# A change to a kernel

A Trainium2 kernel in raw Bass. Each change is traced through the code before it is run; then its result is given, and at the end why.

## The inputs

From the reference program:

~~~python
D_MODEL = 1024
BATCH = 1
SEQ = 256
DEPTH = 2
N_MIXERS = 2
N_POOL_GROUPS = 4
POOL_GROUP = D_MODEL // N_POOL_GROUPS
POOL_WINDOWS = (2, 4, 8, 16)
N_HEADS = 16
QK_NOPE = 64
QK_ROPE = 32
V_HEAD = 64
Q_LORA = D_MODEL // 4
KV_LORA = D_MODEL // 8
ROPE_THETA = 10000.0
D_FF = 11 * D_MODEL // 4
Q_BLOCK = 128
EPS = 1e-6
N_MOD = 9
N_POOL_LAYERS = (DEPTH + 1) // 2
N_MLA_LAYERS = DEPTH // 2
ATTN_SCALE = (QK_NOPE + QK_ROPE) ** -0.5
DEPTH_2 = 1
N_HEADS_A = 8
N_KV_HEADS_A = 2
HEAD_DIM_A = 64
IDX_HEADS = 8
IDX_DIM = 64
TOPK_MAX = 256
CONV_CH = 512
CONV_WIDTH = 31
N_MEM = 256
MEM_HEADS = 4
MEM_HEAD_DIM = 128
N_BRANCHES = 3
N_GROUPS = 4
EXPERTS_PER_GROUP = 8
N_EXPERTS = N_GROUPS * EXPERTS_PER_GROUP
TOP_K_INNER = 2
D_FF_EXPERT = 256
IN_COLS = sum(SPLIT_SIZES)
_drawn_inputs = setup_inputs
def setup_inputs(seed=0):
    out = dict(first_inputs(seed))
    for name, value in second_inputs(seed + 1).items():
        if name != "x":
            out[name + "_2"] = value
    return out
def setup_inputs(seed=0):
    import zlib
    import numpy as np
    out = dict(_drawn_inputs(seed))
    spreads = {}
    factors = {'pool_b': 2.883,
     'mla_q_norm': 4.269,
     'g_mix_2': 3.305,
     'b_gate_2': 8.0,
     'g_qa_2': 8.0,
     'g_ka_2': 8.0,
     'g_idx_k_2': 5.437,
     'conv_b_2': 8.0,
     'ln_g_2': 15.05,
     'ln_b_2': 37.712,
     'g_mem_2': 8.0,
     'g_qm_2': 8.0,
     'g_km_2': 8.0,
     'b_rg_2': 64.0,
     'b_re_2': 58.167,
     'g_ffn_2': 7.681}
    for name, (base, spread) in spreads.items():
        noise = np.random.default_rng([zlib.crc32(name.encode()), seed]).standard_normal(out[name].shape)
        drawn = base * np.exp(spread * noise) if base else spread * noise
        out[name] = __import__('jax').numpy.asarray(drawn.astype(out[name].dtype))
    for name, factor in factors.items():
        out[name] = (out[name] * factor).astype(out[name].dtype)
    return out
~~~

## The kernel

This version passes the check below. Parts that the changes do not touch are left out, as marked.

~~~python
from contextlib import ExitStack
import numpy as np
import concourse.bass as bass
from concourse import mybir
F32 = mybir.dt.float32
F32R = mybir.dt.float32r
I32 = mybir.dt.int32
AF = mybir.ActivationFunctionType
ALU = mybir.AluOpType
AX_X = mybir.AxisListType.X
P = 128
T = 2
S = 256
D = 1024
# ... lines 15 to 29 left out
CONVW = 31
# ... lines 31 to 46 left out
    def put(self, *name):
        self.n += 1
        if name:
            self.same(*name)
        return 1
# ... lines 52 to 71 left out
        self.later, self.rate, self.after = Later(), 1.5, None
        self.holder = {}
    def wait_ge(self, sem, value):
        if value > self.top.get(sem.name, 0):
            self.e.wait_ge(sem, value)
            self.top[sem.name] = value
    def own(self):
        self.wait_ge(self.sem, self.values.n)
# ... lines 80 to 82 left out
        if bank in self.holder:
# ... lines 84 to 176 left out
def build(nc, I, out_ap):
    ctx = ExitStack()
    with ctx:
# ... lines 180 to 183 left out
        pe_done, act_done, dve_done = sem("pe_done"), sem("act_done"), sem("dve_done")
        tp, ta, tv = Values(), Values(), Values()
        PS = ctx.enter_context(nc.psum_tensor("banks", [P, 8, 512], F32))
        PB = [PS[:, i, :] for i in range(8)]
# ... lines 188 to 190 left out
        ident = sb("ident", [P, P])
# ... lines 192 to 195 left out
        G = [Gs[:, i, :] for i in range(3)]
# ... lines 197 to 202 left out
        full = sb("full", [P, 2, 512])
# ... lines 204 to 207 left out
        st = sb("st", [P, 278])
# ... lines 209 to 221 left out
        def ypsum2(t):
            return PS[:, 2 * t:2 * t + 2, :].rearrange("p a b -> p (a b)")
# ... lines 224 to 236 left out
        xn = Arena()(T, D)
        xf = xn.rearrange("p a b -> p (a b)")
        XN_END = T * D
        dgx = [xn[:, 0, t * P:(t + 1) * P] for t in range(T)]
# ... lines 241 to 245 left out
        stk0, stk1, stk2 = G[2][0:8, 256:384], G[2][0:96, 0:128], G[2][0:48, 128:256]
# ... lines 247 to 258 left out
        rc = A(4, S)
        pbb, psr = A(256), A(256)
        psb = A(D)
        mrow = xn
        A = Arena(XN_END)
        lat = xf[:, 0:832].rearrange("p (a b) -> p a b", b=416)
        qr = A(T, 1536)
        kr = A(T, 1536)
        vr = A(T, 1024)
        cqT = xf[:, 1024:1536].rearrange("p (a b) -> p a b", b=S)
        ckT = xf[:, 1536:1792]
        ropeC = A(2, T, 16)
        qk = [wide_bufs[0], wide_bufs[1]]
        pr4 = [wide_bufs[2], A(512)]
        tmp4 = [full[:, 0, :], full[:, 1, :]]
        pT4 = [G[0][:, 0:512], G[0][:, 512:1024]]
        krv = kr.rearrange("p t (h d) -> p t h d", d=96)
        qrv = qr.rearrange("p t (h d) -> p t h d", d=96)
        A = Arena(XN_END)
        QK = A(T, 19, 64)
        V = A(T, 128)
        QM_AT = A.at
        QM = A(T, 4, 128)
        wi = A(T, 8)
        gqk = A(3, 64)
        gqm = A(2, 128)
        rp32 = A(2, T, 32)
        cw = A(4, CONVW)
        uT = A(4, 286)
        mask = A(T, S)
        score = A(T, S)
        pr6 = [wide_bufs[2], adab[:, :]]
        ga = A(2, T, 512)
        om = xf[:, 0:1024].rearrange("p (t n) -> p t n", t=T)
        ca = xf[:, 1024:2048].rearrange("p (t n) -> p t n", t=T)
        gm = [G[1].rearrange("p (t n) -> p t n", t=T), ca]
        gc = QK.rearrange("p t a b -> p (t a b)")[:, 0:2048].rearrange("p (c t n) -> p c t n", c=2, t=T)
        yc = G[0].rearrange("p (k n) -> p k n", n=S)
        ht = G[2]
        pT6 = [ht[:, 0:512], ht[:, 512:1024]]
# ... lines 299 to 305 stand in the diff
        lg = A(T, 36)
        sm_ = A(T, 128)
        A = Arena(QM_AT)
        wr = A(KD, 36)
        rbias = A(36)
        tie = A(8)
        tri = A(2, P)
        iota = A(P)
        sel = [A(T, P) for _ in range(2)]
        share = [A(8) for _ in range(2)]
        xo = A(T, D)
        gx = xn
        chunks, units, main_chunks = plan(I)
        main_units = sum(2 for c in chunks[:main_chunks] if c[4])
        kv_units = [u for u, un in enumerate(units) if chunks[un[0]][0] == ("kv",)]
        k_end, v_end = kv_units[4], kv_units[7] + 1
        unit_of = {}
        for u, (m, h, kk, n) in enumerate(units):
            unit_of[m, h] = u
        ring = [sem(f"ring{i}") for i in range(NRAW)]
        ada_ring = [sem(f"ada_ring{i}") for i in range(NADA)]
        landed, fills = [], [0] * NRAW
        for m, c in enumerate(chunks):
            fills[m % NRAW] += 16 * len(c[1])
            landed.append(fills[m % NRAW])
        def take_unit(eng, key):
            u = eng.unit_at
            m, h, kk, n = units[u]
            assert chunks[m][0][:len(key)] == key, (chunks[m][0], key)
            assert m == eng.chunk_at, (m, eng.chunk_at, key)
            eng.unit_at += 1
            eng.chunk_at += h
            return u, kk, n
        def take_raw(eng, key):
            m = eng.chunk_at
            k, pieces, kk, n, conv = chunks[m]
            assert k[:len(key)] == key and not conv, (k, key)
            eng.chunk_at += 1
            return m, raw[m % NRAW][:, 0:kk * n].rearrange("p (k n) -> p k n", n=n)
        def stream(sp, lo, hi):
# ... lines 346 to 361 left out
        def split_high(act, upto):
            while may_split(act, upto):
# ... lines 364 to 369 left out
                act.e.activation(uh[r][:, 0:w], raw[m % NRAW][:, h * w:(h + 1) * w], AF.Copy).then_inc(
# ... lines 371 to 419 left out
        def tile_products(pe, u, kk, n, k, t, lhi, llo, ready, banks, s0, s1, cols=None):
# ... lines 421 to 437 left out
        def linear(pe, key, K, lhi, llo, ready, banks, first=True, last=True, mid=None, tiles=T, done=None,
                   by_tile=False, mid_k=None):
# ... lines 440 to 457 left out
        def linear_by_tile(pe, key, held, k0, K, lhi, llo, ready, banks, begin=True, mid=None, done=None,
                           mid_at=None):
# ... lines 460 to 481 left out
        def keep_busy(pe, b, n):
            pe.take(b)
            pe.wait_ge(loaded("ident"), 16)
            pe.wait_ge(loaded("sum4"), 16)
            for _ in range(n):
                pe.e.matmul(PB[b][:, 0:P], ident[:, :], sum4[:, :], start=True, stop=True)
# ... lines 488 to 492 left out
        def ada_parts_pe(pe, a, b):
# ... lines 494 to 496 left out
            pe.wait_ge(loaded("ident"), 16)
            pe.wait_ge(loaded("ada_b"), 16)
            pe.take(b)
            pe.e.matmul(PB[b][0:32, :], ident[0:36, r:r + 1].to_broadcast([36, 32]), adab[0:36, :],
# ... lines 501 to 515 left out
        def ada_copy_act(act, a, b, buf):
            act.wait_ge(pe_done, tp("ada_p", a))
            act.own()
            act.e.activation(buf, PB[b], AF.Copy).then_inc(act_done, ta.put("ada_c", a))
# ... lines 520 to 535 left out
        def ada_end_dve(dve, a, b):
# ... lines 537 to 539 left out
            if kind == 2:
                g = G[s % 3][:, half * 512:half * 512 + 512]
                dve.wait_ge(loaded(f"G{s}"), 16)
# ... lines 543 to 573 left out
        def ada_sums_dve(dve, a):
# ... lines 575 to 593 left out
            dve.wait_ge(loaded("ident"), 16)
            dve.wait_ge(loaded("ada_b"), 16)
            dve.own()
            dve.e.scalar_tensor_tensor(buf[0:36, :], adab[0:36, :], ident[0:36, r:r + 1], buf[0:36, :], ALU.mult,
# ... lines 598 to 629 left out
        def squares_act(act, dst, src, *name, junk=full[:, :, :].rearrange("p a b -> p (a b)")):
            act.own()
            act.e.activation(junk, src, AF.Square, accum_out=dst).then_inc(act_done, ta.put(*name))
        def diag_act(act, q, wait_x, **kw):
            for t in range(T):
                wait_x(t)
                squares_act(act, st[:, 4 + t:5 + t], x[:, t, :], "xsq", q, t, **kw)
            rstd_act(act, ("diag", q), st[:, 4:6], D)
        def diag_dve(dve, q):
# ... lines 639 to 641 left out
            for t in range(T):
                dve.e.tensor_scalar(dgx[t], ident[:, :], st[:, 6 + t:7 + t], None, ALU.mult).then_inc(
                    dve_done, tv.put("dg", q, t))
        def turn_pe(pe, q, K, src, ready, bk=(4, 5, 6, 7), diag=False, last=("tl",), by=None, groups=None):
            ready()
            pe.wait_ge(loaded("ident"), 16)
            for g in range(K // 2) if groups is None else groups:
                b = bk[g % len(bk)]
                pe.take(b)
                for k in range(2):
                    for t in range(T):
# ... lines 653 to 655 left out
                        else:
                            mm = pe.e.transpose(o, src(t, 2 * g + k), ident[:, :])
# ... lines 658 to 662 left out
        def full_parts(g):
            return full[:, g % 2, :].rearrange("p (k n) -> p k n", n=S)
        def plain_act(act, q, K, dst, bk=(4, 5, 6, 7), groups=None):
            for g in range(K // 2) if groups is None else groups:
                act.wait_ge(pe_done, tp("T", q, g))
                act.e.activation(dst[:, 2 * g:2 * g + 2, :], bank_parts(bk[g % len(bk)]), AF.Copy).then_inc(
# ... lines 669 to 675 left out
        def scaled_act(act, q, K, dst, groups=None, ahead=1):
            for g in range(K // 2) if groups is None else groups:
                act.wait_ge(dve_done, tv("tf", q, g))
                act.e.activation(dst[:, 2 * g:2 * g + 2, :], full_parts(g), AF.Copy).then_inc(
# ... lines 680 to 685 left out
        def scaled_dve(dve, q, K, dst_h, dst_l, scale, bias, bk=(4, 5, 6, 7), groups=None, ahead=0):
            for g in range(K // 2) if groups is None else groups:
                dve.wait_ge(pe_done, tp("T", q, g))
                dve.own()
                for k in range(2):
                    tf = dve.e.tensor_scalar(full_parts(g)[:, k, :], bank_parts(bk[g % len(bk)])[:, k, :], scale(2 * g + k),
# ... lines 692 to 703 left out
        def pre_pe(pe, s):
            pe.later.flush()
            if s:
                turn_pe(pe, s, KD, lambda t, k: x[:, t, k * P:(k + 1) * P],
                        lambda: pe.wait_ge(dve_done, tv("dg", s, 1)), bk=turn_banks(s), diag=True, last=("tf",))
# ... lines 709 to 723 left out
        def post_act(act, s, *name):
# ... lines 725 to 727 left out
            squares_act(act, st[:, 4:5], ypsum2(0), "sq", s, 0)
            act.wait_ge(dve_done, tv("mul", s, 1))
            squares_act(act, st[:, 5:6], ypsum2(1), "sq", s, 1)
            rstd_act(act, ("post", s), st[:, 4:6], D)
        def post_dve(dve, s, weight, *name):
            dve.wait_ge(pe_done, tp(*name))
            dve.own()
            dve.e.tensor_tensor(xn[:, 1, :], ypsum2(1), G[s % 3], ALU.mult).then_inc(dve_done, tv.put("mul", s, 1))
            dve.wait_ge(act_done, ta("sq", s, 0))
            dve.e.tensor_tensor(xn[:, 0, :], ypsum2(0), G[s % 3], ALU.mult).then_inc(dve_done, tv.put("mul", s, 0))
            dve.wait_ge(act_done, ta("sq", s, 1))
            update_dve(dve, s, weight)
        def update_dve(dve, s, weight):
            rstd_dve(dve, ("post", s), st[:, 6:8], st[:, 4:6], D, weight)
            dve.own()
            for t in range(T):
                dve.e.scalar_tensor_tensor(x[:, t, :], xn[:, t, :], st[:, 6 + t:7 + t], x[:, t, :], ALU.mult,
                                           ALU.add).then_inc(dve_done, tv.put("x", s, t))
        def modulated(q):
            return lambda k: ab[:, q, 0, k:k + 1], lambda k: ab[:, q, 1, k:k + 1]
        def edge_frees(pe, s):
            for t in range(T):
                for b in YB[t]:
                    pe.frees(b, dve_done, tv, "x", s, t)
        def y_frees(pe, *name):
            for t in range(T):
                for b in YB[t]:
                    pe.frees(b, dve_done, tv, *name)
        y_junk = AR[:, XN_END:XN_END + D]
        EDGE_BANKS = (4, 5, 6, 7)
        def edge_part(t, g):
            return full[:, g // 2, (g % 2) * 256:(g % 2) * 256 + 256].rearrange("p (k n) -> p k n", n=P)
        def edge_columns(buf, t, g):
            return buf[:, 2 * g:2 * g + 2, t * P:(t + 1) * P]
        def edge_turn_pe(pe, q, t):
            pe.wait_ge(dve_done, tv("dg", q, t))
            for g in range(4):
                b = EDGE_BANKS[g]
                pe.take(b)
                for k in (2 * g, 2 * g + 1):
                    mm = pe.e.matmul(PB[b][:, (k % 2) * P:(k % 2 + 1) * P], x[:, t, k * P:(k + 1) * P], dgx[t],
                                     start=True, stop=True)
                mm.then_inc(pe_done, tp.put("T", q, t, g))
                pe.frees(b, dve_done, tv, "tf", q, t, g)
        def edge_ready(pe, q):
            return lambda k, t: pe.wait_ge(dve_done, tv("tl", q, t, k // 2))
        def edge_pe(pe, s, q, key, banks, done):
            keep_busy(pe, EDGE_BANKS[3], 16)
            edge_turn_pe(pe, q, 0)
            linear_by_tile(pe, key, 4, 0, KD, lh, ll, edge_ready(pe, q), banks,
                           mid=lambda: edge_turn_pe(pe, q, 1), mid_at=3, done=done)
        def edge_act(act, s, q, key, silu, more=True):
            def high(t, g):
                act.wait_ge(dve_done, tv("tf", q, t, g))
                act.e.activation(edge_columns(hh, t, g), edge_part(t, g), AF.Copy).then_inc(
                    act_done, ta.put("th", q, t, g))
            def x_root(t):
                rstd_act(act, ("diag", q, t), st[:, 104 + t:105 + t], D, o=2 + t)
# ... lines 786 to 797 stand in the diff
            act.wait_ge(dve_done, tv("x", s, 1))
            squares_act(act, st[:, 105:106], x[:, 1, :], junk=xn[:, 1, :])
            x_root(1)
            for t in range(T):
                for g in range(2 - 2 * t, 4):
                    high(t, g)
                if t == 0 and silu:
                    silu_table_act(act)
            held_act(act, key, 4)
            if more:
                split_high(act, act.unit_at + NUNIT - 2)
        def edge_dve(dve, s, q, key, weight, scale, bias, more=True):
            def scaled(t, g):
                b = EDGE_BANKS[g]
                dve.wait_ge(pe_done, tp("T", q, t, g))
                dve.own()
                for k in (2 * g, 2 * g + 1):
                    dve.e.tensor_scalar(edge_part(t, g)[:, k % 2, :], PB[b][:, (k % 2) * P:(k % 2 + 1) * P], scale(k),
                                        bias(k), ALU.mult, ALU.add).then_inc(dve_done, tv.put())
                tv.same("tf", q, t, g)
            def low(t, g):
                dve.wait_ge(act_done, ta("th", q, t, g))
                dve.e.tensor_tensor(edge_columns(hl, t, g), edge_part(t, g), edge_columns(hh, t, g).bitcast(F32),
                                    ALU.subtract).then_inc(dve_done, tv.put("tl", q, t, g))
            def update(t):
                dve.own()
                dve.e.scalar_tensor_tensor(x[:, t, :], xn[:, t, :], st[:, 102 + t:103 + t], x[:, t, :], ALU.mult,
                                           ALU.add).then_inc(dve_done, tv.put("x", s, t))
            def x_rstd(t):
                rstd_dve(dve, ("diag", q, t), st[:, 106 + t:107 + t], st[:, 104 + t:105 + t], D, o=2 + t)
                dve.own()
# ... lines 829 to 837 stand in the diff
            y_rstd(0)
            update(0)
            y_gain(1)
            x_rstd(0)
            y_rstd(1)
            scaled(0, 0)
            scaled(0, 1)
            low(0, 0)
            update(1)
            low(0, 1)
            scaled(0, 2)
            scaled(0, 3)
            low(0, 2)
            x_rstd(1)
            low(0, 3)
            split_low(dve, dve.unit_at + 3)
            scaled(1, 0)
            scaled(1, 1)
            low(1, 0)
            scaled(1, 2)
            low(1, 1)
            scaled(1, 3)
            low(1, 2)
            low(1, 3)
            held_dve(dve, key, 4)
            if more:
                split_low(dve, dve.unit_at + NUNIT - 2)
        def up_banks(b):
            return AB if b else (YB[0][0], YB[0][1])
        def ffn_pe(pe, q, nb, up, down, ready, between, tail=None, begun=False, edge=False):
            def spread(b):
                pe.wait_ge(dve_done, tv("ug", q, b, 1))
                pe.take(6)
                for f in range(2):
                    for t in range(T):
                        mm = pe.e.transpose(PB[6][:, f * S + t * P:f * S + (t + 1) * P],
                                            ug[b % 2][:, t, f * P:(f + 1) * P], ident[:, :])
                mm.then_inc(pe_done, tp.put("gT", q, b))
                pe.frees(6, dve_done, tv, "gl", q, b)
            def outp(b, mid=None):
# ... lines 878 to 924 left out
        def ffn_act(act, q, nb, up, down, between, tail=None, begun=False, edge=False):
            def spread(b):
# ... lines 927 to 929 left out
                act.e.activation(gT_h[b % 2][:, :, :], PB[6][:, :].rearrange("p (a b) -> p a b", b=S),
                                 AF.Copy).then_inc(act_done, ta.put("gh", q, b))
# ... lines 932 to 1042 left out
        START_BUFS = [full[:, 0, :]] + wide_bufs
        x_junk = AR[:, XN_END + 2 * D:XN_END + 3 * D]
        def start_pe(pe):
            pe.wait_ge(loaded("ident"), 16)
            pe.wait_ge(loaded("c"), 16)
            pe.e.transpose(PB[7][:, 0:8], stk0, ident[0:8, 0:8]).then_inc(pe_done, tp.put("cT"))
            pe.wait_ge(loaded("norm_g"), 16)
            pe.e.transpose(PB[6][:, 0:96], stk1, ident[0:96, 0:96])
# ... lines 1051 to 1055 left out
            def turn(groups):
                turn_pe(pe, 0, KD, lambda t, k: x[:, t, k * P:(k + 1) * P],
                        lambda: pe.wait_ge(dve_done, tv("dg", 0, 1)), diag=True, last=("tf",), groups=groups)
# ... lines 1059 to 1061 left out
            pe.e.transpose(PB[6][:, 128:128 + NSMALL], stk2[0:NSMALL, :], ident[0:NSMALL, 0:NSMALL]).then_inc(
# ... lines 1063 to 1082 left out
        def start_act(act):
            act.wait_ge(pe_done, tp("cT"))
            act.e.activation(sc[:, :], PB[7][:, 0:8], AF.Silu).then_inc(act_done, ta.put("sc"))
            diag_act(act, 0, lambda t: act.wait_ge(loaded(f"x{t}"), 16), junk=x_junk)
# ... lines 1087 to 1104 left out
        def start_dve(dve):
# ... lines 1106 to 1108 left out
            dve.wait_ge(loaded("ident"), 16)
# ... lines 1110 to 1128 left out
        def mem_norm_act(act):
            yield 0.5
            act.wait_ge(loaded("mem"), 16)
            squares_act(act, st[:, 8:9], mrow[:, 0, :], junk=mem_junk)
            yield 0.5
            squares_act(act, st[:, 9:10], mrow[:, 1, :], "memsq", junk=mem_junk)
# ... lines 1135 to 1161 left out
        def kv_pe(pe):
# ... lines 1163 to 1167 left out
            turn_pe(pe, 1, KD, lambda t, k: x[:, t, k * P:(k + 1) * P], lambda: pe.wait_ge(dve_done, tv("dg", 1, 1)),
# ... lines 1169 to 1177 left out
        def kv_act(act):
# ... lines 1179 to 1183 left out
            for t in range(T):
                act.e.activation(KM[:, t, :], PB[4 + t], AF.Copy).then_inc(act_done, ta.put("k", t))
# ... lines 1186 to 1191 left out
            for g in range(4):
                act.wait_ge(pe_done, tp("T", 1, g))
                for k in range(2):
                    kk = 2 * g + k
                    act.e.activation(hp[:, kk, 8:264], bank_parts(g)[:, k, :], AF.Identity, bias=ab[:, 1, 1, kk:kk + 1],
                                     scale=ab[:, 1, 0, kk:kk + 1]).then_inc(act_done, ta.put())
# ... lines 1198 to 1202 left out
        def v_act(act):
            units_act(act, ("kv",), KD)
            act.wait_ge(pe_done, tp("v"))
            for t in range(T):
                act.e.activation(VM[:, t, :], PB[4 + t], AF.Copy).then_inc(act_done, ta.put("v", t))
# ... lines 1208 to 1229 left out
        def pool_pe(pe, m, w):
            pe.wait_ge(dve_done, tv("pb"))
            for g in range(4):
                for t in range(T):
# ... lines 1234 to 1236 left out
                    pe.e.matmul(PB[b][:, (g % 2) * 256:(g % 2) * 256 + 256], ident[0:4, g:g + 1].to_broadcast([4, P]),
# ... lines 1238 to 1295 left out
        class Heads:
            def __init__(self, q, nh, hd, vd, q_row, k_row, kshare, v_row, o_row, scale, pr, pT, weight, masked=False,
# ... lines 1298 to 1301 left out
                self.scale, self.pr, self.pT, self.masked = scale, pr, pT, masked
# ... lines 1303 to 1311 left out
        def heads_pe(pe, A, ready):
            q, hd, vd = A.q, A.hd, A.vd
            def zero(h):
                ready(h)
                pe.take(6)
                for t in range(T if A.fresh(h) else 0):
                    pe.e.transpose(PB[6][0:hd, S + t * P:S + (t + 1) * P], A.k_row(h // A.kshare, t), ident[:, :])
                for t in range(T):
                    mm = pe.e.transpose(PB[6][0:hd, t * P:(t + 1) * P], A.q_row(h, t), ident[:, :])
                mm.then_inc(pe_done, tp.put("qkT", q, h))
                pe.frees(6, act_done, ta, "qk", q, h)
            def one(h):
# ... lines 1324 to 1329 left out
                mm.then_inc(pe_done, tp.put("score", q, h))
# ... lines 1331 to 1334 left out
            def two(h):
# ... lines 1336 to 1338 left out
                for n, (c, t) in enumerate(A.pairs):
                    c0 = A.scores(t).start + c * P
                    mm = pe.e.transpose(PB[7][:, n * P:(n + 1) * P], A.pr[i][:, c0:c0 + P], ident[:, :])
# ... lines 1342 to 1369 left out
        def heads_act(act, A):
            q, hd = A.q, A.hd
            for h in range(A.nh + 3):
                yield A.weight
                if h < A.nh:
                    act.wait_ge(pe_done, tp("qkT", q, h))
                    if h >= 2:
                        act.wait_ge(pe_done, tp("score", q, h - 2))
                    w = 2 * S if A.fresh(h) else S
                    act.e.activation(qk[h % 2][0:hd, 0:w], PB[6][0:hd, 0:w], AF.Copy).then_inc(
                        act_done, ta.put("qk", q, h))
                if 1 <= h <= A.nh:
# ... lines 1382 to 1386 left out
                    for t in range(T):
                        src = full[:, i, A.scores(t)] if A.masked else PB[AB[i]][:, A.scores(t)]
                        scale = A.scale if A.rows is None else A.rows(k)[:, t:t + 1]
                        act.e.activation(A.pr[i][:, A.scores(t)], src, AF.Exp, bias=A.m2[i][:, t:t + 1],
                                         scale=scale, accum_out=A.sums[:, 2 * k + t:2 * k + t + 1]).then_inc(
                            act_done, ta.put())
                    ta.same("exp", q, k)
                if 2 <= h <= A.nh + 1:
# ... lines 1395 to 1399 left out
                    act.e.activation(A.pT[k % 2][:, 0:w], PB[7][:, 0:w], AF.Copy).then_inc(
                        act_done, ta.put("pT", q, k))
            yield 1.2
        def heads_dve(dve, A, extra=None):
            q, vd = A.q, A.vd
            for h in range(A.nh + 3):
                yield A.weight
                if 1 <= h <= A.nh:
# ... lines 1408 to 1410 left out
                    dve.wait_ge(pe_done, tp("score", q, k))
                    if A.masked:
                        dve.own()
                        dve.e.tensor_tensor(full[:, i, P:2 * S], PB[AB[i]][:, P:2 * S], seen(mask), ALU.add).then_inc(
                            dve_done, tv.put("sm", q, k))
                        dve.own()
                        for t in range(T):
                            dve.e.tensor_reduce(A.m2[i][:, t:t + 1], full[:, i, A.scores(t)], AX_X, ALU.max).then_inc(
# ... lines 1419 to 1423 left out
                    if A.rows is None:
                        neg = dve.e.tensor_scalar(A.m2[i], A.m2[i], -A.scale, None, ALU.mult)
# ... lines 1426 to 1442 left out
        MLA = Heads("mla", 16, 96, 64, lambda h, t: qrv[:, t, h, :], lambda h, t: krv[:, t, h, :], 1,
                    lambda c, h: vr[:, c, h * 64:(h + 1) * 64],
                    lambda t: xn[:, t, :].rearrange("p (h d) -> p h d", d=64), 96 ** -0.5, pr4, pT4, 1.6)
# ... lines 1446 to 1452 left out
        def xn_part(t, k):
            return xn[:, t, k * P:(k + 1) * P]
        def mla_pe(pe):
# ... lines 1456 to 1459 left out
            for t in range(T):
                pe.wait_ge(dve_done, tv("lat", t))
                for k in LAT_ORDER:
# ... lines 1463 to 1465 left out
                    mm = pe.e.transpose(PB[b][:, t * P:(t + 1) * P], lat[:, t, k * P:(k + 1) * P],
                                        ident[:, :])
# ... lines 1468 to 1514 left out
        def mla_act(act):
            edge_act(act, 3, 4, ("mi",), silu=False, more=False)
            for t in range(T):
                act.wait_ge(dve_done, tv("lat", t))
                for c, (a, n) in enumerate(LAT):
                    act.own()
                    act.e.activation(full[:, t, a:a + n], lat[:, t, a:a + n], AF.Square, scale=n ** -0.5,
                                     accum_out=st[:, 10 + 2 * t + c:11 + 2 * t + c]).then_inc(act_done, ta.put())
                rstd_act(act, ("lat", t), st[:, 10 + 2 * t:12 + 2 * t], 1, 2 * t)
            for n, nm in enumerate(("mla_w_uk", "mla_w_uv")):
                skip_raw(act, (nm,))
                for c in range(2):
                    for t in range(T):
# ... lines 1528 to 1530 left out
                        if n == 0:
                            kc = act.e.activation(krv[:, t, 8 * c:8 * c + 8, 0:64],
                                                  src.rearrange("p (h d) -> p h d", d=64), AF.Copy,
                                                  scale=lat_root(t, 1))
                        else:
                            kc = act.e.activation(vr[:, t, c * 512:(c + 1) * 512], src, AF.Copy, scale=lat_root(t, 1))
# ... lines 1537 to 1542 left out
            for c in (0, 2):
                for t in range(T):
                    act.wait_ge(pe_done, tp("q", t, c))
                    act.e.activation(qr[:, t, c * 512:(c + 1) * 512], PB[QB[t][c]], AF.Copy,
                                     scale=lat_root(t, 0)).then_inc(act_done, ta.put("q", t, c))
# ... lines 1548 to 1613 left out
        NORMS = {"ki": (lambda t: QK[:, t, 10:11, :], 1, 64, in_two(ht), st[:, 20:22], st[:, 22:24], 1.0),
                 "qa": (lambda t: QK[:, t, 0:10, :], 10, 64, (G[0], G[1]), st[:, 20:40], qa_rr, 0.125),
                 "qm": (lambda t: QM[:, t, :, :], 4, 128, in_two(G[0]), st[:, 108:116], qm_rr, 128 ** -0.5),
# ... lines 1617 to 1708 left out
        def index_pe(pe):
            def turn(h):
                for t in range(T):
                    pe.wait_ge(dve_done, tv("rope", "ki" if h < 0 else "qi", 1))
                    pe.take(6)
                    mm = pe.e.transpose(PB[6][0:64, t * P:(t + 1) * P], QK[:, t, 11 + h if h >= 0 else 10, :], ident[:, :])
# ... lines 1715 to 1733 left out
        def index_act(act):
            def turned(h):
# ... lines 1736 to 1738 left out
                act.e.activation(pr6[0][0:64, 0:S] if h < 0 else qk[h % 2][0:64, 0:S], PB[6][0:64, 0:S],
                                 AF.Copy).then_inc(act_done, ta.put("ix", h))
            def relu(h):
# ... lines 1742 to 1746 left out
                act.e.activation(pT6[h % 2][:, P:2 * S], PB[AB[h % 2]][:, P:2 * S], AF.Relu, scale=0.125).then_inc(
# ... lines 1748 to 1756 left out
        def index_dve(dve):
            yield 0.0
            yield 1.05
            for h in range(8):
# ... lines 1761 to 1764 left out
                for t in range(T):
                    o, v = score[:, t, KEYS[t]], rl[:, t, KEYS[t]]
# ... lines 1767 to 1772 left out
        def index_rest_dve(dve):
            yield INDEX_REST[0]
            sc_, mk = seen(score), seen(mask)
            dve.wait_ge(loaded("cap"), 16)
            dve.own()
            dve.e.tensor_tensor(sc_, sc_, mk, ALU.min).then_inc(dve_done, tv.put())
            for r in range(8):
                for t in range(T):
                    yield INDEX_REST[1 + t]
                    m8, v = st[:, 260 + 8 * t:268 + 8 * t], score[:, t, KEYS[t]]
                    dve.own()
                    dve.e.max(m8, v).then_inc(dve_done, tv.put())
                    dve.own()
                    dve.e.match_replace(v, m8, v, MARK).then_inc(dve_done, tv.put())
            yield INDEX_REST[-1]
            dve.own()
            dve.e.tensor_scalar(sc_, sc_, MARK, None, ALU.is_equal).then_inc(dve_done, tv.put())
            dve.own()
            dve.e.scalar_tensor_tensor(mk, mk, 0.0, sc_, ALU.is_gt, ALU.mult).then_inc(dve_done, tv.put())
            dve.own()
            dve.e.tensor_scalar(mk, mk, -1.0, -NEG, ALU.add, ALU.mult).then_inc(dve_done, tv.put("mask"))
        DVE_TAPS = [(k, j) for j in range(CONVW - PE_TAPS) for k in range(4)]
        PE_LIST = [(k, j) for j in range(CONVW - PE_TAPS, CONVW) for k in range(4)]
        class Taps:
            def __init__(self, todo):
                self.todo, self.n = todo, 0
            def some(self, n):
                for _ in range(min(n, len(self.todo) - self.n)):
                    self.n += 1
                    yield self.n - 1, self.todo[self.n - 1]
        def taps_dve(dve, taps, n):
            for i, (k, j) in taps.some(n):
                y, u, w = yc[:, k, :], uT[:, k, j:j + S], cw[:, k, j:j + 1]
                dve.wait_ge(act_done, ta("uT", 2))
                dve.own()
                if j == 0:
                    tap = dve.e.tensor_scalar(y, u, w, col("conv_b_2", k), ALU.mult, ALU.add)
                else:
                    tap = dve.e.scalar_tensor_tensor(y, u, w, y, ALU.mult, ALU.add)
                tap.then_inc(dve_done, tv.put("tap", k, j))
# ... lines 1813 to 1821 stand in the diff
                pe.wait_ge(act_done, ta("dg", i))
# ... lines 1823 to 1829 stand in the diff
        def gate_rows_dve(dve):
            low = gb[32:38, 0:512]
            dve.wait_ge(loaded("b_gate"), 32)
            dve.e.memset(gb[:, 0:518].bitcast(F32), 0.0).then_inc(dve_done, tv.put())
            dve.own()
            dve.e.tensor_tensor(gsel[0:38, :], ident[0:38, 0:6], ident[0:38, 32:38], ALU.add).then_inc(
                dve_done, tv.put())
            dve.e.tensor_copy(gbias[0:6, :], adab[0:6, :]).then_inc(dve_done, tv.put())
            dve.e.tensor_copy(low, adab[32:38, :]).then_inc(dve_done, tv.put())
            dve.own()
            dve.e.tensor_tensor(gbias[32:38, :], adab[32:38, :], low.bitcast(F32), ALU.subtract).then_inc(
                dve_done, tv.put("gb"))
        def gates_pe(pe, g, c, mid=None):
            j = 2 * g + c
            pe.wait_ge(dve_done, tv("gb"))
            for b in PAIRS[0]:
                pe.take(b)
                pe.e.matmul(PB[b], gsel[:, j:j + 1].to_broadcast([P, P]), gbias, start=True, stop=False)
            linear(pe, ("gt",), KD, lh, ll, edge_ready(pe, "mix"), [[b] for b in PAIRS[0]], first=False, mid=mid,
                   done=("gate", g, c), by_tile=True)
            for t, b in enumerate(PAIRS[0]):
                pe.frees(b, act_done, ta, "gate", g, c, t)
        def gates_act(act, g, c, mid=None):
            def leave():
                for t, b in enumerate(PAIRS[0]):
                    act.wait_ge(pe_done, tp("gate", g, c, t))
                    act.e.activation(gate_place(g, c, t), PB[b], AF.Copy).then_inc(act_done, ta.put("gate", g, c, t))
            units_act(act, ("gt",), KD, mid=mid, end=leave)
        def sigmoid_act(act, g):
            for c in range(2):
                act.own()
                v = gate_place(g, c, slice(0, T))
                act.e.activation(v, v, AF.Sigmoid).then_inc(act_done, ta.put("sigmoid", g, c))
        BRANCH_BANKS = {0: [[1, 1], [3, 3]], 2: YB, 1: [[4, 6], [5, 7]]}
        WO_BANKS = [[4, 0], [5, 1]]
        GA_BANKS = (0, 1, 2, 3)
        OA_BANKS = (0, 2)
        lnh, lnl = hh[:, 4:8, :], hl[:, 4:8, :]
        def branch_pe(pe, g, lhi, llo, ready, mids={}):
            got = [take_unit(pe, ("br",)) for _ in range(4)]
# ... lines 1870 to 1898 left out
        def mix_pe(pe):
# ... lines 1900 to 1902 left out
            def conv_turn():
                pe.wait_ge(loaded("conv_w"), 16)
                pe.take(7)
                for k in range(4):
                    mm = pe.e.transpose(PB[7][:, k * 32:k * 32 + CONVW], cwr[:, k * P:(k + 1) * P],
                                        ident[0:CONVW, 0:CONVW])
                mm.then_inc(pe_done, tp.put("cwT"))
                pe.frees(7, dve_done, tv, "cw")
                pe.wait_ge(dve_done, tv("u", 1))
                for k0, b in ((0, 5), (2, 6)):
                    pe.take(b)
                    for k in range(2):
                        for t in range(T):
                            mm = pe.e.transpose(PB[b][:, k * S + t * P:k * S + (t + 1) * P],
                                                ca[:, t, (k0 + k) * P:(k0 + k + 1) * P], ident[:, :])
                    mm.then_inc(pe_done, tp.put("uT", k0))
                    pe.frees(b, act_done, ta, "uT", k0)
# ... lines 1920 to 1946 left out
            taps = Taps(PE_LIST)
            taps_pe(pe, taps, 8)
            turn_pe(pe, "om", 4, om_part, lambda: pe.wait_ge(dve_done, tv("o", "qm", 1, 0)))
            taps_pe(pe, taps, 999)
            for k in range(4):
                pe.wait_ge(dve_done, tv("tap", k, CONVW - PE_TAPS - 1))
                for t in range(T):
                    mm = pe.e.matmul(PB[6 + t][:, k * P:(k + 1) * P], yc[:, k, t * P:(t + 1) * P], ident[:, :],
# ... lines 1955 to 1985 left out
        def mix_act(act):
            def conv_turned():
                for k0, b in ((0, 5), (2, 6)):
                    act.wait_ge(pe_done, tp("uT", k0))
                    act.wait_ge(dve_done, tv("u0"))
                    act.e.activation(uT[:, k0:k0 + 2, 30:286], bank_parts(b), AF.Copy).then_inc(
                        act_done, ta.put("uT", k0))
            for n, (nm, _, _) in enumerate(PROJ):
# ... lines 1994 to 1998 left out
                for t in range(T):
                    if n == 0:
                        act.wait_ge(pe_done, tp("pj", nm, t))
                    src = PB[PAIRS[n % 2][t]]
                    if nm == "ki":
                        act.e.activation(QK[:, t, 10, :], src[:, 0:64], AF.Copy).then_inc(act_done, ta.put())
                        out = act.e.activation(wi[:, t, :], src[:, 64:72], AF.Copy, scale=8 ** -0.5)
                    elif nm == "qi":
                        out = act.e.activation(QK[:, t, 11:19, :], f64(src), AF.Copy)
                    elif nm == "ca":
                        out = act.e.activation(ca[:, t, :], src, AF.Copy)
                    elif nm == "cg":
                        out = act.e.activation(full[:, t, :], src, AF.Sigmoid)
                    elif nm == "q":
                        out = act.e.activation(QK[:, t, 0:8, :], f64(src), AF.Copy)
                    elif nm == "kv":
                        act.e.activation(QK[:, t, 8:10, :], f64(src[:, 0:128]), AF.Copy).then_inc(act_done, ta.put())
                        out = act.e.activation(V[:, t, :], src[:, 128:256], AF.Copy)
                    else:
                        out = act.e.activation(QM[:, t, :, :], src.rearrange("p (h d) -> p h d", d=128), AF.Copy)
                    out.then_inc(act_done, ta.put("pj", nm, t))
                if nm == "ki":
                    act.later.add(norm_act(act, "ki", lambda: None))
                    act.later.add(idle(*KI_STEPS, 1.15, 1.15))
                elif nm == "qi":
                    act.later.add(idle(2.6, 2.6))
                    act.later.add(index_act(act))
                    act.later.add(idle(*INDEX_REST))
                elif nm == "kv":
                    act.later.add(norm_act(act, "qa", lambda: None))
                    act.later.add(squares_steps_act(act, "qm", lambda: None))
                    act.later.add(idle(*QA_STEPS, 3.0, 3.0))
                    act.later.add(root_step_act(act, "qm"))
                    act.later.add(heads_act(act, QA), "qa")
            for g, c in GATES[:5]:
                gates_act(act, g, c, conv_turned if (g, c) == (0, 0) else None)
            act.later.flush("qa")
            sigmoid_act(act, 0)
            act.later.add(heads_act(act, QMEM), "qm")
            gates_act(act, *GATES[5], mid=lambda: plain_act(act, "oa", 4, bh, bk=OA_BANKS))
            held_act(act, ("br",), 4)
# ... lines 2040 to 2046 stand in the diff
            held_act(act, ("br",), 4, 2)
            sigmoid_act(act, 2)
            act.wait_ge(dve_done, tv("ss", "ln"))
            rstd_act(act, "ln", st[:, 50:52], 1)
            silu_table_act(act)
            for g in range(2):
                act.wait_ge(pe_done, tp("T", "ln", g))
                for k in range(2):
                    act.e.activation(full_parts(g)[:, k, :], bank_parts(4 + g)[:, k, :], AF.Silu,
                                     bias=col("ln_b_2", 2 * g + k), scale=col("ln_g_2", 2 * g + k)).then_inc(
                        act_done, ta.put())
                ta.same("lnf", "ln", g)
                act.own()
                act.e.activation(lnh[:, 2 * g:2 * g + 2, :], full_parts(g), AF.Copy).then_inc(
                    act_done, ta.put("th", "ln", g))
            split_high(act, act.unit_at + 3)
            sigmoid_act(act, 1)
            held_act(act, ("br",), 4, 2)
            plain_act(act, "ga", KD, hh, bk=GA_BANKS, groups=(0, 1))
            units_act(act, ("wo",), KD - 2, mid=lambda: plain_act(act, "ga", KD, hh, bk=GA_BANKS, groups=(2, 3)),
                      mid_k=2)
            held_act(act, ("wo",), 2, 4)
        def mix_dve(dve):
            taps = Taps(DVE_TAPS)
            def conv_weights():
                dve.wait_ge(pe_done, tp("cwT"))
                dve.e.tensor_copy(cw, PB[7][:, 0:128].rearrange("p (k j) -> p k j", j=32)[:, :, 0:CONVW]).then_inc(
                    dve_done, tv.put("cw"))
            for n, (nm, _, _) in enumerate(PROJ):
                if n == 0:
                    edge_dve(dve, 5, "mix", ("pj",), 0.5, lambda k: col("g_mix_2", k), lambda k: 0.0)
                    dve.e.memset(uT[:, :, 0:30], 0.0).then_inc(dve_done, tv.put("u0"))
                else:
                    units_dve(dve, ("pj",), KD)
                if nm == "ki":
                    dve.later.add(norm_dve(dve, "ki"))
                    dve.later.add(ki_normed_dve(dve))
                    dve.later.add(rope_steps_dve(dve, "ki", 10, 1, lambda: None))
                elif nm == "qi":
# ... lines 2086 to 2088 left out
                elif nm == "cg":
                    for t in range(T):
                        dve.wait_ge(act_done, ta("pj", "cg", t))
                        dve.e.tensor_tensor(ca[:, t, :], ca[:, t, :], full[:, t, :], ALU.mult).then_inc(
                            dve_done, tv.put("u", t))
                elif nm == "kv":
# ... lines 2095 to 2099 left out
                    dve.later.add(heads_dve(dve, QA, lambda: taps_dve(dve, taps, 4)), "qa")
# ... lines 2101 to 2103 left out
            dve.later.add(heads_dve(dve, QMEM, lambda: taps_dve(dve, taps, 4)), "qm")
# ... lines 2105 to 2114 left out
            taps_dve(dve, taps, 6)
            split_low(dve, dve.unit_at + 3)
            plain_dve(dve, "om", 4, bh, bl)
            taps_dve(dve, taps, 999)
# ... lines 2119 to 2185 left out
        def hf_turn_pe(pe, t):
            for q in range(2):
# ... lines 2188 to 2190 left out
                for k in range(4):
                    mm = pe.e.transpose(PB[b][:, k * P:(k + 1) * P], x[:, t, (4 * q + k) * P:(4 * q + k + 1) * P],
                                        ident[:, :])
# ... lines 2194 to 2237 left out
        def route_act(act):
            act.e.activation(st[:, 258:259], sum4[:, 0:1], AF.Sqrt).then_inc(act_done, ta.put())
            for t in range(T):
                act.wait_ge(dve_done, tv("x", 6, t))
                squares_act(act, st[:, 4 + t:5 + t], x[:, t, :], "xsq", "moe", t)
                if t == 0:
                    act.wait_ge(pe_done, tp("T", "hf", 0, 1))
                    act.e.activation(hf_part(0, 1), hf_bank(0, 1), AF.Copy).then_inc(act_done, ta.put("hf", 0, 1))
# ... lines 2246 to 2349 left out
        def back_pe(pe, g, b=7):
# ... lines 2351 to 2353 left out
            for t in range(T):
                pe.e.transpose(PB[b][:, t * P:(t + 1) * P], sel[g % 2][:, t, :], ident[:, :])
# ... lines 2356 to 2360 left out
        def back_act(act, g, b=7):
# ... lines 2362 to 2365 left out
            act.e.activation(selT[g % 2], PB[b][:, 0:S], AF.Copy).then_inc(act_done, ta.put())
            act.e.activation(share[g % 2], PB[b][:, S:264], AF.Copy).then_inc(act_done, ta.put("back", g))
# ... lines 2368 to 2376 left out
        def gathered_act(act, g, q, b=7):
# ... lines 2378 to 2380 left out
            act.e.activation(GH[g % 2][:, 4 * q:4 * q + 4, :], PB[b].rearrange("p (k n) -> p k n", n=P),
                             AF.Copy).then_inc(act_done, ta.put("high", g, q))
# ... lines 2383 to 2420 left out
        def y_act(act, g, h):
# ... lines 2422 to 2424 left out
            act.e.activation(y_high(g, h), as_high(PB[2 * (g % 2) + h], y_high(g, h)), AF.Copy).then_inc(
# ... lines 2426 to 2450 left out
        def experts_pe(pe):
            def spread(b):
# ... lines 2453 to 2455 left out
                for f in range(2):
                    mm = pe.e.transpose(PB[6][:, f * P:(f + 1) * P], upart[i][:, f * P:(f + 1) * P], ident[:, :])
# ... lines 2458 to 2505 left out
        def experts_act(act):
            def spread(b):
# ... lines 2508 to 2510 left out
                act.e.activation(gT_h[b % 2][:, :, 0:P], PB[6][:, 0:256].rearrange("p (a b) -> p a b", b=P),
                                 AF.Copy).then_inc(act_done, ta.put("ueh", b))
# ... lines 2513 to 2594 left out
        def dense_dve(dve):
# ... lines 2596 to 2599 left out
            for t in range(T):
                dve.e.tensor_tensor(x[:, t, :], x[:, t, :], ypsum2(t), ALU.add).then_inc(
# ... lines 2602 to 2660 left out
        def gpsimd(e):
# ... lines 2662 to 2664 left out
            def gate_norm(s):
                load(f"G{s}", G[s % 3], I["norm_g"][s // 3, 2 * (s % 3) + 1:2 * (s % 3) + 2, :].to_broadcast([P, D]))
# ... lines 2667 to 2707 left out
            load("cap", mask, I["cap_c"].rearrange("p (t n) -> p t n", n=S))
# ... lines 2709 to 2723 left out
        def sync(e):
            sp = Engine(e, None, None, 0)
            sp.e.dma_start(stk0, I["c"].rearrange("a (k p) -> (a k) p", p=P)).then_inc(loaded("c"), 16)
            sp.e.dma_start(ident[:, :], I["ident_c"]).then_inc(loaded("ident"), 16)
# ... lines 2728 to 2793 left out
~~~

## The check

Each version is built for the chip and then run in the instruction-level simulator with its race detector on. The run must end, and the outputs must be finite and agree with the reference within bounds. A version can fail by a data race, a semaphore race, a deadlock, NaN or inf, wrong values, a read of memory that it has not written, or a refusal by the build. The simulator fills memory that was never written with NaN and refuses most reads of bytes that still belong to an earlier tile.

## Change 1, to the kernel above

~~~diff
--- before.py
+++ after.py
@@ -299,7 +299,9 @@
         KM, VM = kvm[:, 0, :, :], kvm[:, 1, :, :]
         KMv = KM.rearrange("p t (h d) -> p t h d", d=P)
         cwr = om[0:CONVW, 0, :]
-        dg = [v[:, t, h * P:(h + 1) * P] for v in (mask, score) for t in range(T) for h in range(2)]
+        dg = [v[:, t, h * P:(h + 1) * P] for v in (mask, score) for t in range(T) for h in range(2)] + [
+            full[:, t, h * P:(h + 1) * P] for t in range(T) for h in range(4)]
+        NDG = len(dg)
         grow = ht
         A = Arena(XN_END)
         hf = A(KD, S)
@@ -786,12 +788,16 @@
             act.wait_ge(loaded("sum4"), 16)
             act.e.activation(st[:, 258:259], sum4[:, 0:1], AF.Sqrt).then_inc(act_done, ta.put())
             for t in range(T):
-                act.wait_ge(pe_done, tp("y", s, t))
+                if t == 0:
+                    act.wait_ge(pe_done, tp("y", s, t))
+                else:
+                    act.wait_ge(dve_done, tv("yg", s, t))
                 squares_act(act, st[:, 100 + t:101 + t], ypsum2(t), "sq", s, t, junk=y_junk)
                 rstd_act(act, ("post", s, t), st[:, 100 + t:101 + t], D, o=t)
-            act.wait_ge(dve_done, tv("x", s, 0))
-            squares_act(act, st[:, 104:105], x[:, 0, :], junk=xn[:, 0, :])
-            x_root(0)
+                if t == 0:
+                    act.wait_ge(dve_done, tv("x", s, 0))
+                    squares_act(act, st[:, 104:105], x[:, 0, :], junk=xn[:, 0, :])
+                    x_root(0)
             high(0, 0)
             high(0, 1)
             split_high(act, act.unit_at + 3)
@@ -829,9 +835,12 @@
                 dve.e.tensor_scalar(dgx[t], ident[:, :], st[:, 106 + t:107 + t], None, ALU.mult).then_inc(
                     dve_done, tv.put("dg", q, t))
             def y_gain(t):
-                dve.wait_ge(act_done, ta("sq", s, t))
+                if t == 0:
+                    dve.wait_ge(act_done, ta("sq", s, t))
+                else:
+                    dve.wait_ge(pe_done, tp("y", s, t))
                 dve.own()
-                dve.e.tensor_tensor(xn[:, t, :], ypsum2(t), G[s % 3], ALU.mult).then_inc(dve_done, tv.put())
+                dve.e.tensor_tensor(xn[:, t, :], ypsum2(t), G[s % 3], ALU.mult).then_inc(dve_done, tv.put("yg", s, t))
             def y_rstd(t):
                 rstd_dve(dve, ("post", s, t), st[:, 102 + t:103 + t], st[:, 100 + t:101 + t], D, weight, o=t)
             y_gain(0)
@@ -1813,9 +1822,9 @@
         def taps_act(act, taps, n):
             for i, (k, j) in taps.some(n):
                 act.wait_ge(dve_done, tv("o", "qa", 1, 0))
-                if i >= 8:
-                    act.wait_ge(pe_done, tp("tap", i - 8))
-                act.e.activation(dg[i % 8], ident[:, :], AF.Copy, scale=cw[:, k, j:j + 1]).then_inc(
+                if i >= NDG:
+                    act.wait_ge(pe_done, tp("tap", i - NDG))
+                act.e.activation(dg[i % NDG], ident[:, :], AF.Copy, scale=cw[:, k, j:j + 1]).then_inc(
                     act_done, ta.put("dg", i))
         def taps_pe(pe, taps, n):
             for i, (k, j) in taps.some(n):
@@ -1823,7 +1832,7 @@
                 for t in range(T):
                     if i == 0:
                         pe.take(6 + t)
-                    mm = pe.e.matmul(PB[6 + t][:, k * P:(k + 1) * P], uT[:, k, j + t * P:j + (t + 1) * P], dg[i % 8],
+                    mm = pe.e.matmul(PB[6 + t][:, k * P:(k + 1) * P], uT[:, k, j + t * P:j + (t + 1) * P], dg[i % NDG],
                                      start=(i == 0), stop=False)
                 mm.then_inc(pe_done, tp.put("tap", i))
         gsel, gbias = gb[:, 512:518], gb[:, 0:512]
@@ -2040,7 +2049,7 @@
             act.later.flush("qm")
             ta.same("ht")
             taps = Taps(PE_LIST)
-            taps_act(act, taps, 8)
+            taps_act(act, taps, NDG)
             split_high(act, act.unit_at + 3)
             plain_act(act, "om", 4, bh)
             taps_act(act, taps, 999)
~~~

### Trace

1. The diff, hunk by hunk.
 - `dg` gains eight views of `full` (`full[:, t, h * P:(h + 1) * P]`, t 0..1, h 0..3). `NDG = len(dg)` = 8 + 8 = 16.
 - `edge_act`: for t = 1 the wait becomes `dve_done` at `("yg", s, 1)`. The x[0] squares and `x_root(0)` move between the two y squares.
 - `edge_dve.y_gain`: t = 1 waits on `pe_done` `("y", s, 1)` instead of `("sq", s, 1)`, and its increment gets the name `("yg", s, t)`. Touched: PSUM banks 2 and 3, `xn[:, 1, :]`, `st` columns.
 - `taps_act` and `taps_pe`: the modulus and reuse distance go from 8 to 16.
 - `mix_act`: the first call issues 16 diagonals, not 8.

2. New ACT order in the edge: wait y0; square y0 (`sq 0`); root of post 0; wait `("x", s, 0)`; square x0; `x_root(0)`; wait `("yg", s, 1)`; square y1; root of post 1. DVE order: `y_gain(0)` (waits sq 0), `y_rstd(0)` (post 0), `update(0)` giving x0, `y_gain(1)` (waits pe y1), `x_rstd(0)` (diag 0), `y_rstd(1)` (post 1). Is there a cycle? ACT's wait for x0 needs only sq 0 and post 0, both issued before it. ACT's wait for yg 1 needs DVE past `update(0)` and PE's y1, and neither needs a later ACT item. DVE's wait for diag 0 is met by ACT before ACT reaches the yg 1 wait, and post 1 follows yg 1. The two queues advance alternately and the cycle does not exist.

3. PSUM banks. `ypsum2(1)` is `PS[:, 2:4, :]`, banks 2 and 3. The Trainium skill's PSUM page makes two engines in one bank and quadrant a collision, reads against reads included. DVE reads 2 and 3 in `y_gain(1)`, and ACT waits for that instruction's own increment before its square. What else can ACT read meanwhile? It squares `x[:, 0, :]` into `xn[:, 0, :]`, all SBUF. For t = 0 the order is the mirror: ACT first, then DVE after `sq 0`. PE writing tile 1 is excluded by `dve.wait_ge(pe_done, tp("y", s, t))`, the same value on which ACT's square of both banks relied. No bank overlap remains.

4. Reuse of banks 2 and 3: formerly the last reader of tile 1 was DVE, now it is ACT. Does a release come too early? `edge_frees` uses `("x", s, t)`. For t = 1 that is `update(1)`, after `y_rstd(1)`, which takes the root named `("post", s, 1)`, produced by ACT after the square of y1. So x1 implies the ACT read is complete. The gain increment had no name before, so no printed free could point at it by name. The caller of `y_frees(pe, *name)` is left out; a DVE name standing between the gain and x1 cannot be seen there.

5. `xn[:, 1, :]` is written by `y_gain(1)` without waiting on `sq 1`. Who else may hold those bytes? Earlier ACT work is covered since `y_gain(0)` waited on `sq 0`, which comes later in the FIFO than all of the sublayer's preceding ACT work. Earlier PE reads are covered by `pe y 1`, matmuls completing in program order as the tensor page says. ACT's next use of the half is junk for x1, behind `act.wait_ge(dve_done, tv("x", s, 1))`, and `update(1)` reads it before that. ACT's junk for x0 is `xn[:, 0, :]`, disjoint, after `update(0)` has read it. `dgx` lies in `xn[:, 0, 0:256]` and is written in `x_rstd(0)` behind ACT's root for diag 0. `y_junk` starts at XN_END, outside `xn`, and `squares_act` calls `act.own()` before rewriting it. Closed.

6. Statistics: y sums go to `st[:, 100 + t]`, x0's to column 104, with `o=t` and `o=2 + t` keeping helper slots apart. Post 1 uses o = 1, diag 0 uses o = 2. Moving x0 ahead changes no column. Values named by `ta.put` follow emission order, so the renumbering is consistent with the FIFO. `("yg", s, t)` is put once per t for an edge s.

7. Views of `full`: `sb("full", [P, 2, 512])`. h = 3 gives columns 384:512, in bounds. Slot 8 is `full[:, 0, 0:128]`, slot 15 is `full[:, 1, 384:512]`. The ACT output and PE moving operand are [128, 128] in SBUF, starting at partition 0. `tmp4` and the Exp sources already treat `full` as plain float32, as `mask` and `score` are. Legal.

8. Tap trips. ACT i = 0..15: no tap wait, slots 0..15. i = 16: waits tap 0, rewrites slot 0. i = 23: waits tap 7, slot 7. Last i: waits tap i - 16, slot i % 16. PE uses `dg[i % NDG]` after `ta("dg", i)`, and its increment is on the t = 1 matmul, the later of two. Slots agree on both sides, and each rewrite waits for the exact prior reader.

9. Does issuing 16 first stall something? The first 16 need only `("o", "qa", 1, 0)`. PE consumes 8, then turns `om`, waiting on `("o", "qm", 1, 0)` from DVE. ACT has flushed `qm` before the taps, so it owes that head nothing. ACT then does `split_high` by 3 units and `plain_act(act, "om", 4, bh)`, waiting on PE's turn. At i = 16 ACT waits on tap 0, already issued by PE before the turn. No cycle.

10. Earlier users of `full` against the writes to slots 8..15. The gate sigmoid of `cg` is read by DVE in `("u", t)`, long before QA's outputs. Masked heads: DVE writes `full[:, i, P:2 * S]`, reduces it, and ACT reads it in Exp. The DVE accesses come before `("o", "qa", 1, 0)` on DVE, and the final output depends through the probabilities on all Exp work. `taps_act` waits for that value, and ACT is FIFO. QMEM's masked flag is on a left-out line; even if set, before `act.later.flush("qm")` ends ACT has waited for DVE's `mx` ahead of each Exp, and for PE's `prT`, which PE issues behind `exp`. Closed both ways.

11. Later users of `full`. The first printed one is ACT's Silu into `full_parts(g)[:, k, :]`, behind `tp("T", "ln", g)`. The `ln` transposes are issued on PE after the taps, as the normalisation needs the banks 6 and 7 that the taps fill. Hence all diagonal reads are complete. Printed `plain_act` for `om` moves PSUM straight to `bh`, and the NORMS scratches shown are `ht` and G buffers. No default-junk `squares_act` runs in `mix_act` between the taps.

12. DVE's lines 2105 to 2114 and 2119 to 2185, where branches are combined with gates, are left out. A temporary in `full` for branch 0 could race with slots 8..15. The printed lines do not show one; gates have space in `ga`, `gm` and `gc`, six [P, T, 512] pieces for six gate halves.

13. Weighing: the riskiest new access is ACT's write of diagonals 8..15 into `full`, closed for visible readers by `act.wait_ge(dve_done, tv("o", "qa", 1, 0))` and for the later Silu by `tp("T", "ln", g)`. The edge swap is closed by the `yg` wait and by post 1 preceding x1. The residual risk is a data race through an unprinted DVE scratch. The forecast is a pass.

Verdict before the run: it passes the check (chance of passing: 84 in 100).

### Result

The version passed the check.

## Why change 1 passed

A near version failed with a data race:

~~~text
PsumBankConflict: PSUM bank conflict (core 0): Activation READ(banks) and the earlier DVE READ(banks) both use PSUM bank 0, partitions 0-31, and nothing orders them: the earlier instruction is DVE instruction #518 and engine Activation is only synchronized with DVE instructions through #516.
Prior Instruction I-14308 : DVE TensorTensor wait:S[pe_done]>=217 out=[dt.float32@arena_set:[[10816, 128], [1, 1024]]] in=[dt.float32@banks_set:[[4096, 128], [1, 1024]], dt.float32@Gs_set+2048:[[3072, 128], [1, 1024]]] op=AluOpType.mult  update:S[dve_done]++1
[cut]
~~~

From that version to this one (the hunks that bear on the fault; 4 others are left out):

~~~diff
--- before.py
+++ after.py
@@ -787,5 +789,8 @@
             act.e.activation(st[:, 258:259], sum4[:, 0:1], AF.Sqrt).then_inc(act_done, ta.put())
             for t in range(T):
-                act.wait_ge(pe_done, tp("y", s, t))
+                if t == 0:
+                    act.wait_ge(pe_done, tp("y", s, t))
+                else:
+                    act.wait_ge(dve_done, tv("yg", s, t))
                 squares_act(act, st[:, 100 + t:101 + t], ypsum2(t), "sq", s, t, junk=y_junk)
                 rstd_act(act, ("post", s, t), st[:, 100 + t:101 + t], D, o=t)
@@ -831,6 +836,10 @@
                     dve_done, tv.put("dg", q, t))
             def y_gain(t):
-                dve.wait_ge(pe_done, tp("y", s, t))
-                dve.e.tensor_tensor(xn[:, t, :], ypsum2(t), G[s % 3], ALU.mult).then_inc(dve_done, tv.put())
+                if t == 0:
+                    dve.wait_ge(act_done, ta("sq", s, t))
+                else:
+                    dve.wait_ge(pe_done, tp("y", s, t))
+                dve.own()
+                dve.e.tensor_tensor(xn[:, t, :], ypsum2(t), G[s % 3], ALU.mult).then_inc(dve_done, tv.put("yg", s, t))
             def y_rstd(t):
                 rstd_dve(dve, ("post", s, t), st[:, 102 + t:103 + t], st[:, 100 + t:101 + t], D, weight, o=t)
~~~

The easiest break is both engines reading the same y banks. `ypsum2(t)` covers banks 0 and 1 for t = 0, and 2 and 3 for t = 1. ACT squares them and DVE multiplies them by `G[s % 3]`.

This version orders each pair, in opposite directions. For t = 0, ACT waits only on PE, and `dve.wait_ge(act_done, ta("sq", s, t))` holds DVE back. For t = 1, DVE waits only on PE, and `act.wait_ge(dve_done, tv("yg", s, t))` holds ACT back. No cycle arises: ACT's wait for `yg` 1 needs x0, which needs only `sq` 0 and root 0, both earlier in ACT's queue.

The near version had `pe_done` `("y", s, t)` on both engines and for both tiles. Its message names DVE `TensorTensor` I-14308, multiplying, behind `pe_done>=217`, with an output at the start of the arena (`xn[:, 0, :]`). It also names an ACT read of bank 0, with DVE instruction #518 unordered because ACT was synchronized only through #516. ACT's instruction is cut; likely the t = 0 `Square`. The rule comes from the message, and the Trainium skill's PSUM page agrees: read against read in one bank and quadrant collides.

For the printed users of `full`, the diagonals hold by `act.wait_ge(dve_done, tv("o", "qa", 1, 0))` in `taps_act`, by the tap wait at distance `NDG`, and, from the later Silu on, by `tp("T", "ln", g)`.

The trace in hindsight. The forecast was right. Step 3 decided it: it applied the read-against-read rule and found a wait for each tile, and step 2 excluded the cycle those opposed waits might form. The recount agrees: 16 slots; i = 23 reuses slot 7 after tap 7; `dgx` occupies columns 0 to 255 of `xn[:, 0, :]`; six gate places. Steps 4 and 6 rest on the left-out bodies of the root helpers, and step 4 also on unseen callers of `y_frees`. Step 10 leaves QMEM's mask flag open, step 11 infers the place of the `ln` transposes, and step 12 guesses that no unprinted DVE scratch uses `full`. The pass settles these doubts for the simulator only; no chip run is shown.

To carry over. When a change alters which engine reads a PSUM bank first, check that for every tile one of the two readers waits for the other's read to be complete, since a shared wait on the producer leaves two reads colliding. Then walk both queues for a cycle when the direction differs between tiles.
